# A change to a kernel

A Trainium2 kernel in raw Bass. Each change is traced through the code before it is run; then its result is given, and at the end why.

## The inputs

From the reference program:

~~~python
D_MODEL = 2048
BATCH = 1
SEQ = 256
DEPTH = 1
GRID_W = 64
CTX_LEN = 256
EPS = 1e-6
A_WIDTH = D_MODEL // 2
A_HEAD = 64
A_HEADS = A_WIDTH // A_HEAD
A_DECAY_RANK = 64
A_ICLR_RANK = 64
A_LN_EPS = 64e-5
B_WIDTH = D_MODEL // 2
B_HEADS = 4
B_KEY = B_WIDTH // 2
B_DK = B_KEY // B_HEADS
B_DV = B_WIDTH // B_HEADS
B_GATE_RANK = 16
B_GATE_NORM = 16.0
B_CHUNK = 64
IN_SIZES = (3 * A_WIDTH, A_WIDTH, 2 * A_DECAY_RANK, 2 * A_ICLR_RANK,
            B_KEY, B_KEY, B_WIDTH, B_WIDTH, 2 * B_GATE_RANK, D_MODEL, D_MODEL)
P_IN = 3 * A_WIDTH + A_WIDTH + 2 * A_DECAY_RANK + 2 * A_ICLR_RANK + 2 * B_KEY + 2 * B_WIDTH + 2 * B_GATE_RANK + 2 * D_MODEL
_first_inputs = first_inputs
_narrow_inputs = first_inputs
DEPTH_2 = 2
HEAD_DIM = 128
ROPE_THETA = 10000.0
NORM_EPS = 1e-6
A_HEADS_2 = 8
A_WIDTH_2 = A_HEADS_2 * HEAD_DIM
DIL_CONFIGS = ((128, 1), (512, 4), (2048, 16))
B_VDIM = 2 * HEAD_DIM
B_WIDTH_2 = B_HEADS * B_VDIM
Q_BLOCK = 128
C_HEADS = D_MODEL // HEAD_DIM
def setup_inputs(seed=0):
    out = dict(first_inputs(seed))
    for name, value in second_inputs(seed + 1).items():
        if name != "x":
            out[name + "_2"] = value
    return out
def setup_inputs(seed=0):
    import zlib
    import numpy as np
    out = dict(_drawn_inputs(seed))
    spreads = {}
    factors = {'norm_ab_2': 4.393, 'subln_ab_2': 8.0, 'norm_c_2': 8.0, 'final_norm_2': 2.84}
    for name, (base, spread) in spreads.items():
        noise = np.random.default_rng([zlib.crc32(name.encode()), seed]).standard_normal(out[name].shape)
        drawn = base * np.exp(spread * noise) if base else spread * noise
        out[name] = __import__('jax').numpy.asarray(drawn.astype(out[name].dtype))
    for name, factor in factors.items():
        out[name] = (out[name] * factor).astype(out[name].dtype)
    return out
~~~

## The kernel

This version passes the check below. Parts that the changes do not touch are left out, as marked.

~~~python
import itertools
import math
from contextlib import ExitStack
import concourse.bass as bass
from concourse import mybir
F32 = mybir.dt.float32
F32R = mybir.dt.float32r
ALU = mybir.AluOpType
ACT = mybir.ActivationFunctionType
AX = mybir.AxisListType
P = 128
T = 256
KT = 16
UK = 8
RING = 4
LEAD = 3
# ... lines 17 to 20 left out
PAIRS = 8
# ... lines 22 to 25 left out
U_LORA, U_PAIR, U_GLA, U_MERGE, U_OUT, U_HEAD, U_DIFF = 6, 8, 12, 6, 2, 8, 16
S_LORA = 0
S_PAIR = S_LORA + U_LORA
S_GLA = S_PAIR + U_PAIR * PAIRS
# ... lines 30 to 56 left out
def build(nc, stream, xT, par, pair_par, gk_w, consts, consts2, outT):
    ctx = ExitStack()
    with ctx:
# ... lines 60 to 63 left out
        raw = [sb(f"raw{r}", UK * P).ap().rearrange("p (k n) -> p k n", k=UK) for r in range(RING)]
        whi = [sb(f"whi{r}", UK * P, F32R).ap().rearrange("p (k n) -> p k n", k=UK) for r in range(RING)]
        wlo = [sb(f"wlo{r}", UK * P, F32R).ap().rearrange("p (k n) -> p k n", k=UK) for r in range(RING)]
# ... lines 67 to 106 left out
        hi_done = sem("hi_done")
        lo_done = sem("lo_done")
        unit_used = sem("unit_used")
        def load_unit(sp, slot, unit):
            sp.dma_start(raw[slot].rearrange("p k n -> p (k n)"), stream[bass.ds(unit, 1)].rearrange("a p n -> (a p) n")
                         if not isinstance(unit, int) else stream[unit]).then_inc(raw_in[slot], 16)
        def split_hi(act, slot, s):
# ... lines 114 to 120 left out
            if not isinstance(s, int) or s >= RING:
                act.wait_ge(unit_used, s - (RING - 1))
            nc.scalar.activation(whi[slot], raw[slot], ACT.Copy).then_inc(hi_done, 1)
        def split_lo(pool, slot, s):
            if not isinstance(s, int):
                i, per, k = s
                s = i * per + k
            pool.wait_ge(hi_done, s + 1)
            if not isinstance(s, int) or s >= RING:
                pool.wait_ge(unit_used, s - (RING - 1))
            nc.gpsimd.tensor_tensor(wlo[slot], raw[slot], whi[slot].bitcast(F32), ALU.subtract).then_inc(lo_done, 1)
        def mm_unit(pe, slot, s, out, sel, k0, first, last):
            pe.wait_ge(lo_done, s + 1)
            ins = None
            for k in range(UK):
                mh, ml = ahi[:, sel, k0 + k, :], alo[:, sel, k0 + k, :]
                nc.tensor.matmul(out, whi[slot][:, k, :], mh, start=first and k == 0, stop=False)
                nc.tensor.matmul(out, whi[slot][:, k, :], ml, start=False, stop=False)
                ins = nc.tensor.matmul(out, wlo[slot][:, k, :], mh, start=False, stop=last and k == UK - 1)
            return ins.then_inc(unit_used, 1)
# ... lines 141 to 147 left out
        def mm_wide(pe, slot, s, bank, hl, k0, first, last, tile_ready=None):
            pe.wait_ge(lo_done, s + 1)
            both_parts = ps[:, bank, :].rearrange("p (b t) -> p b t", b=2)
            ins = None
            for k in range(UK):
                if tile_ready is not None:
                    tile_ready(k0 + k)
                nc.tensor.matmul(both_parts, whi[slot][:, k, :], hl[:, :, k0 + k, :], start=first and k == 0, stop=False)
                ins = nc.tensor.matmul(ps[:, bank, 0:T], wlo[slot][:, k, :], hl[:, 0, k0 + k, :], start=False,
                                       stop=last and k == UK - 1)
            return ins.then_inc(unit_used, 1)
# ... lines 159 to 210 left out
        def sp_mod(sp):
            with sp.Fori(1, U_MOD // DEEP) as i:
# ... lines 213 to 216 left out
        def sp_stream(sp):
            for s in range(U_LORA):
                if s >= RING:
                    sp.wait_ge(lo_done, s - RING + 1)
                load_unit(sp, s % RING, U_MOD + s)
        def sp_loop(sp, base, n):
            with sp.Fori(0, n // RING) as i:
                for r in range(RING):
                    sp.wait_ge(lo_done, i * RING + (base + r - RING + 1))
# ... lines 226 to 231 left out
        def dve_cond(dve):
# ... lines 233 to 241 left out
            nc.vector.tensor_tensor(chl[:, :, 2:4], scond, chl[:, :, 0:2].bitcast(F32), ALU.subtract).then_inc(s_clo, 1)
# ... lines 243 to 254 left out
        def pe_mod(pe):
            pe.wait_ge(s_clo, 1)
            pe.wait_ge(s_sel, 1)
            for m in range(U_MOD):
# ... lines 259 to 264 left out
                else:
                    n = SPLIT.index(m)
                    pe.wait_ge(mod_lo, n + 1)
                    for b in range(2):
                        nc.tensor.matmul(ps[0:4, QBANK[q] + b, :], chl[:, k, :], whi[n % RING][:, 4 * b:4 * b + 4, :],
                                         start=k == 0, stop=False, skip_group_check=True)
                    for b in range(2):
                        ins = nc.tensor.matmul(ps[0:2, QBANK[q] + b, :], chl[:, k, 0:2], wlo[n % RING][:, 4 * b:4 * b + 4, :],
# ... lines 273 to 310 left out
        def dve_hl(dve, k):
            for s in range(2):
                dve.wait_ge(s_xn, 2 * k + s + 1)
                dve.wait_ge(s_hhi, 2 * k + s + 1)
                nc.vector.scalar_tensor_tensor(alo[:, s, k, :], xin[:, s, k, :], mod_v[:, k, s:s + 1],
                                               ahi[:, s, k, :].bitcast(F32), ALU.add, ALU.subtract).then_inc(s_hlo, 1)
        def act_mod(act):
            for m in range(U_MOD):
                if m not in PLAIN:
# ... lines 320 to 323 left out
                    nc.scalar.activation(whi[n % RING].rearrange("p k n -> p (k n)"), mraw[m % DEEP], ACT.Copy)\
# ... lines 325 to 351 left out
        def dve_mod(dve):
            def lora_lo(s):
                dve.wait_ge(hi_done, s + 1)
                nc.vector.tensor_tensor(wlo[s], raw[s], whi[s].bitcast(F32), ALU.subtract).then_inc(lo_done, 1)
            for m in range(U_MOD):
                if m not in PLAIN:
# ... lines 358 to 361 left out
                    nc.vector.tensor_tensor(wlo[n % RING].rearrange("p k n -> p (k n)"), mraw[m % DEEP],
                                            whi[n % RING].rearrange("p k n -> p (k n)").bitcast(F32), ALU.subtract)\
# ... lines 364 to 385 left out
        def pool_mod(pool):
            pool.wait_ge(lo_done, 3)
            split_lo(pool, 3, 3)
        s_lcp = sem("s_lcp")
        def pe_lora(pe):
            def step(kt, t, slot, k):
                out = ps[:, 2 + t, :]
                nc.tensor.matmul(out, whi[slot][:, k, :], ahi[:, :, kt, :], start=kt == 0, stop=False)
                nc.tensor.matmul(out, whi[slot][:, k, :], alo[:, :, kt, :], start=False, stop=False)
                return nc.tensor.matmul(out, wlo[slot][:, k, :], ahi[:, :, kt, :], start=False, stop=kt == KT - 1)
            pe.wait_ge(lo_done, 3)
            for k in range(UK):
                pe.wait_ge(s_hlo, 2 * k + 2)
                for t in range(3):
                    ins = step(k, t, t, k)
                    if k == UK - 1:
                        ins.then_inc(unit_used, 1)
                if k == 0:
                    pe_turn(pe, 3)
            for t in range(3):
                pe.wait_ge(lo_done, 4 + t)
# ... lines 407 to 409 left out
                ins.then_inc(unit_used, 1)
        def act_lora(act):
            for s in range(RING, U_LORA + LEAD):
                split_hi(act, s % RING, s)
            act.wait_ge(unit_used, 6)
# ... lines 415 to 417 left out
        def pool_lora(pool):
            for s in range(RING, U_LORA + LEAD):
                split_lo(pool, s % RING, s)
# ... lines 421 to 477 left out
        def pair_unit(j, n):
            return S_PAIR + j * U_PAIR + n
        def sp_pairs(sp):
            for i in range(PAIRS):
                if i < 2:
                    sp.dma_start(params[i], pair_par[i]).then_inc(R["pst_in"].sem, 16)
                for n in range(U_PAIR):
                    s = pair_unit(i, n)
                    sp.wait_ge(lo_done, s - RING + 1)
# ... lines 487 to 505 left out
        def pieces(pe, s, out, sel, k0, per):
            pe.wait_ge(lo_done, s + 1)
            for k in range(UK):
                mh, ml = ahi[:, sel, k0 + k, :], alo[:, sel, k0 + k, :]
                nc.tensor.matmul(out, whi[s % RING][:, k, :], mh, start=k0 + k == 0, stop=False)
                nc.tensor.matmul(out, whi[s % RING][:, k, :], ml, start=False, stop=False)
                ins = nc.tensor.matmul(out, wlo[s % RING][:, k, :], mh, start=False, stop=k0 + k == KT - 1)
                if k == UK - 1:
                    ins.then_inc(unit_used, 1)
                if (k + 1) % per == 0:
                    yield
        def proj(pe, j):
            def tile(n, out, sel, per):
                for u in range(2):
                    yield from pieces(pe, pair_unit(j, n + u), out, sel, UK * u, per)
# ... lines 521 to 558 left out
        def pe_inverse(pe, i, feed):
# ... lines 560 to 644 left out
            for lv in range(1, LEVELS + 1):
                for d in range(2):
                    if lv == 1:
                        R["ev_x"].wait(pe, i * 2 + d + 1)
                    else:
                        R["x_up"].wait(pe, i * 8 + (lv - 2) * 2 + d + 1)
                    apart(pe)
                    for h, a, e, b in cells():
                        m, x = MB[side(b), d, cell(h, a, e)], X[side(b), cell_x(d, h, a, e)]
                        if lv < LEVELS:
                            o = (h * 2 + a) * H
                            ins = nc.tensor.matmul(ps[side(e), 2 + 2 * d + b, o:o + H], m, halved(x, lv, d), start=True, stop=True)
# ... lines 657 to 660 left out
                    if lv > 1 or d:
                        R["xt_ev"].wait(pe, i * 10 + (lv - 1) * 2 + d)
# ... lines 663 to 667 left out
                    beside(2 * (lv - 1) + d)
                    if lv == 1 and d and i:
                        R["dsq"].wait(pe, i)
                        nc.tensor.matmul(ps[:, 0, T:], headw, ytmp, start=True, stop=True).then_inc(R["var_mm"].sem, 1)
                for d in range(2):
                    R["xt_ev"].wait(pe, i * 10 + (lv - 1) * 2 + d + 1)
                    R["y_ev"].wait(pe, i * 10 + (lv - 1) * 2 + d + 1)
                    apart(pe)
                    for h, a, b, e in cells():
                        x = XT[side(e), d, cell(h, a, b)]
                        if lv < LEVELS:
                            y = ((b * 2 + h) * 2 + a) * H
                            ins = nc.tensor.matmul(spaced(ps[side(b), 2 + 2 * d + e, :], lv)[:, :, h * 2 + a, :], x,
                                                   YY[side(e), d, y:y + H].rearrange("p (q m) -> p q m", m=1 << lv),
                                                   start=True, stop=True)
                        else:
                            o = ((h * 2 + a) * 2 + b) * H
                            ins = nc.tensor.matmul(ps[side(e), 2 + 2 * d, o:o + H], YY[side(e), d, cell(h, a, b)],
                                                   halved(x, lv, 1 - d).squeeze(1), start=True, stop=True)
                    ins.then_inc(R["x_mm" if lv < LEVELS else "xtf_mm"].sem, 1)
# ... lines 688 to 789 left out
        def act_hi(act, j, n):
            s = pair_unit(j, n)
# ... lines 792 to 804 left out
        def act_pad_k(act, j):
            act.wait_ge(unit_used, pair_unit(j, 2))
# ... lines 807 to 810 left out
        def act_pad_r(act, j):
            act.wait_ge(unit_used, pair_unit(j, 4))
# ... lines 813 to 815 left out
        def act_pad_v(act, j):
            act.wait_ge(unit_used, pair_unit(j, 6))
# ... lines 818 to 849 left out
        def act_inverse(act, i):
            def turned(lv, d):
                R["t_mm"].wait(act, i * 10 + (lv - 1) * 2 + d + 1)
# ... lines 853 to 855 left out
            act.wait_ge(unit_used, pair_unit(i, 8))
# ... lines 857 to 893 left out
                nc.scalar.activation(tok2[:, 512 * d:512 * d + 512], ps[:, 7, :], ACT.Copy).then_inc(R["kt_ok"].sem, 1)
            act_hi(act, i + 1, 4)
            R["zc"].wait(act, i + 1)
            nc.scalar.activation(zs, zt, ACT.Tanh, scale=0.5).then_inc(R["tz"].sem, 1)
            turned(5, 0)
            R["vt_mm"].wait(act, i + 1)
            nc.scalar.activation(VT, ps[:, 7, :].rearrange("p (c f) -> p c f", c=4), ACT.Copy).then_inc(R["vt_ok"].sem, 1)
            turned(5, 1)
        def act_scan(act, i):
            j = i + 1
            def rhs(q):
                R["rhs_mm"].wait(act, i * 8 + q + 1)
                nc.scalar.activation(RR.rearrange("p (h v) -> p h v", h=2), ps[:, 2:4, 0:C], ACT.Copy)\
                    .then_inc(R["rhs_ev"].sem, 1)
            def solved(q):
                R["u_mm"].wait(act, i * 8 + q + 1)
                nc.scalar.activation(UU.rearrange("p (h v) -> p h v", h=2), ps[:, 2:4, C:2 * C], ACT.Copy)\
                    .then_inc(R["u_ev"].sem, 1)
            if j == PAIRS:
                for q in range(8):
                    rhs(q)
                    solved(q)
                    if q % 2 == 0:
                        act_hi(act, j, 5 + q // 2)
                return
            rhs(0)
            act_pad_k(act, j)
            solved(0)
            act_tanh_w(act, j)
            rhs(1)
            act_hi(act, j, 5)
            solved(1)
            act_tanh_a(act, j)
            rhs(2)
            act_pad_r(act, j)
            act_ksq(act, j)
            solved(2)
            act_hi(act, j, 6)
            rhs(3)
            act_norm_ln(act, j)
            solved(3)
            act_norm_exp(act, j)
            act_exp_neg(act, j)
            rhs(4)
            act_exp(act, j)
            solved(4)
            act_hi(act, j, 7)
            rhs(5)
            act_hi(act, j + 1, 0)
            solved(5)
            rhs(6)
            act_pad_v(act, j)
            solved(6)
            act_hi(act, j + 1, 1)
            rhs(7)
            act_hi(act, j + 1, 2)
            solved(7)
        def act_pairs(act):
            R["pad_zero"].wait(act, 3)
            R["kconst"].wait(act, 3)
            act_hi(act, 0, 3)
            act_tanh_w(act, 0)
            act_hi(act, 0, 4)
            act_tanh_a(act, 0)
            act_hi(act, 0, 5)
            act_exp_neg(act, 0)
            act_exp(act, 0)
            act_pad_k(act, 0)
            act_hi(act, 0, 6)
            act_hi(act, 0, 7)
            act_pad_r(act, 0)
            act_ksq(act, 0)
            act_norm_ln(act, 0)
            act_norm_exp(act, 0)
            act_hi(act, 1, 0)
            act_pad_v(act, 0)
            for i in range(PAIRS):
                act_inverse(act, i)
                act_scan(act, i)
        def pool_pairs(pool):
# ... lines 974 to 982 stand in the diff
            return mask.unsqueeze(1).broadcast_to([P, 8, C])
        def conv(dve, j, pad, ctx_pad, out, done, ready, weights):
            R[ready[0]].wait(dve, ready[1])
            n = 9 if ctx_pad is None else 12
            ox = out[:, 0:T].rearrange("p (y x) -> p y x", y=4)
            for k in range(9):
                win = pad[:, k // 3:k // 3 + 4, k % 3:k % 3 + 64]
                w = weights[:, k:k + 1]
                if k == 0:
                    nc.vector.tensor_scalar(ox, win, w, None, ALU.mult).then_inc(R[done].sem, 1)
                else:
                    R[done].wait(dve, j * n + (k if ctx_pad is None else k + max(0, min(k - 1, 3))))
                    nc.vector.scalar_tensor_tensor(ox, win, w, ox, ALU.mult, ALU.add).then_inc(R[done].sem, 1)
                yield
                if ctx_pad is not None and 1 <= k <= 3:
                    win = ctx_pad[:, k - 1:k + 255]
                    w = weights[:, 2 + k:3 + k]
                    oc = out[:, T:]
                    if k == 1:
                        nc.vector.tensor_scalar(oc, win, w, None, ALU.mult).then_inc(R[done].sem, 1)
                    else:
                        R[done].wait(dve, j * n + 2 * k)
                        nc.vector.scalar_tensor_tensor(oc, win, w, oc, ALU.mult, ALU.add).then_inc(R[done].sem, 1)
                    yield
        def dve_half(dve, j):
            pp = params[j % 2]
            R["pst_in"].wait(dve, j * 16 + 16)
            if j:
                R["ta_ok"].wait(dve, j * 2)
            nc.vector.tensor_scalar(hpar[:, 0:4], pp[:, PP["w0"]:PP["w0"] + 4], 0.5, None, ALU.mult).then_inc(R["hp"].sem, 1)
            nc.vector.tensor_scalar(hpar[:, 4:5], pp[:, PP["k_a"]:PP["k_a"] + 1], 0.5, None, ALU.mult)\
                .then_inc(R["hp"].sem, 1)
            R["hp"].wait(dve, j * 3 + 2)
            nc.vector.tensor_scalar(hpar[:, 5:6], hpar[:, 4:5], -1.0, 1.0, ALU.mult, ALU.add).then_inc(R["hp"].sem, 1)
        def dve_decay(dve, j):
            TW = turns[j % 2]
            R["tw_ok"].wait(dve, j * 2 + 2)
            nc.vector.tensor_scalar(TW, TW, -DECAY / 2, -DECAY / 2, ALU.mult, ALU.add).then_inc(R["logw"].sem, 1)
            R["logw"].wait(dve, j + 1)
            nc.vector.tensor_tensor_scan(CW[:, 0, :], keep, TW[:, 0, :], 0.0, ALU.mult, ALU.add).then_inc(R["cw"].sem, 1)
            nc.vector.tensor_tensor_scan(CW[:, 1, ::-1], keep, TW[:, 1, ::-1], 0.0, ALU.mult, ALU.add)\
                .then_inc(R["cw"].sem, 1)
        def dve_conv_k(dve, j):
            yield from conv(dve, j, padk, padc, kc, "conv_k", ("pad_k", j * 2 + 2), params[j % 2][:, PP["k"]:PP["k"] + 9])
        def dve_conv_r(dve, j):
            yield from conv(dve, j, padr, None, rc, "conv_r", ("pad_r", j + 1), params[j % 2][:, PP["r"]:PP["r"] + 9])
        def dve_conv_v(dve, j):
            if j:
                R["vt_mm"].wait(dve, j)
            yield from conv(dve, j, padk, padc, vc, "conv_v", ("pad_v", j * 2 + 2), params[j % 2][:, PP["v"]:PP["v"] + 9])
        def dve_keys(dve, j):
            pp = params[j % 2]
            R["conv_k"].wait(dve, j * 12 + 12)
            nc.vector.tensor_scalar(kkn, kc, pp[:, PP["k_k"]:PP["k_k"] + 1], None, ALU.mult).then_inc(R["kk"].sem, 1)
        def dve_norm_k(dve, j):
            R["rsn"].wait(dve, j + 1)
            R["kk"].wait(dve, j + 1)
            nc.vector.tensor_tensor(kkn, kkn, halves[j % 2], ALU.mult).then_inc(R["kkn_ok"].sem, 1)
        def dve_beta(dve, j):
            R["kkn_ok"].wait(dve, j + 1)
            R["ta_ok"].wait(dve, j * 2 + 2)
            if j:
                R["bt_mm"].wait(dve, 2 * j)
            nc.vector.scalar_tensor_tensor(BE, TA, 1.0, kkn.unsqueeze(1).broadcast_to([P, 2, 512]), ALU.add, ALU.mult)\
                .then_inc(R["be1"].sem, 1)
        def dve_kd(dve, j):
            R["hp"].wait(dve, j * 3 + 3)
            R["be1"].wait(dve, j + 1)
            nc.vector.tensor_scalar(TA, TA, hpar[:, 4:5], hpar[:, 5:6], ALU.mult, ALU.add).then_inc(R["kd"].sem, 1)
        def dve_keyed(dve, j):
            R["exps"].wait(dve, j * 2 + 1)
            R["be1"].wait(dve, j + 1)
            nc.vector.scalar_tensor_tensor(BE, BE, 0.5, KA, ALU.mult, ALU.mult).then_inc(R["be_ok"].sem, 1)
        def dve_keyed_ways(dve, j):
            R["kd"].wait(dve, j + 1)
            nc.vector.tensor_tensor(TA, TA, kc.unsqueeze(1).broadcast_to([P, 2, 512]), ALU.mult).then_inc(R["kd2"].sem, 1)
        def dve_scaled_keys(dve, j):
            R["kd2"].wait(dve, j + 1)
            R["be_ok"].wait(dve, j + 1)
            nc.vector.tensor_tensor(KA, KA, TA, ALU.mult).then_inc(R["ka_ok"].sem, 1)
# ... lines 1063 to 1065 left out
            R["exps"].wait(dve, j * 2 + 2)
            R["kkn_ok"].wait(dve, j + 1)
            for d in range(2):
                at, before = (slice(1, C), slice(0, C - 1)) if d == 0 else (slice(0, C - 1), slice(1, C))
                nc.vector.scalar_tensor_tensor(eight(AL[:, d, :])[:, :, at], eight(CW[:, d, :])[:, :, before], -1.0,
                                               k8[:, :, at], ALU.mult, ALU.mult).then_inc(R["ar_ok"].sem, 1)
                edge = slice(0, 1) if d == 0 else slice(C - 1, C)
                nc.vector.tensor_scalar(eight(AL[:, d, :])[:, :, edge], k8[:, :, edge], -1.0, None, ALU.mult)\
                    .then_inc(R["ar_ok"].sem, 1)
        def dve_rho(dve, j):
            DECS = decays[j % 2]
            R["conv_r"].wait(dve, j * 9 + 9)
            nc.vector.tensor_tensor(halves[j % 2].rearrange("p (d t) -> p d t", d=2), CW[:, :, 0:T],
                                    rc.unsqueeze(1).broadcast_to([P, 2, T]), ALU.mult).then_inc(R["rho_ok"].sem, 1)
            ends = eight(CW[:, 0, :])[:, :, C - 1]
            nc.vector.tensor_copy(DECS[:, 0:4, 0], ends[:, 4:8]).then_inc(R["dec_ok"].sem, 1)
            nc.vector.tensor_copy(DECS[:, 4:8, 0], ends[:, 0:4]).then_inc(R["dec_ok"].sem, 1)
            nc.vector.tensor_copy(DECS[:, :, 1], eight(CW[:, 1, :])[:, ::-1, 0]).then_inc(R["dec_ok"].sem, 1)
        def dve_bonus_in(dve, j):
            R["kd2"].wait(dve, j + 1)
            if j:
                R["bonus_mm"].wait(dve, j)
            nc.vector.tensor_tensor(bon, TA[:, 0, 0:T], TA[:, 1, 0:T], ALU.add).then_inc(R["bon1"].sem, 1)
            R["bon1"].wait(dve, j + 1)
            R["conv_r"].wait(dve, j * 9 + 9)
            nc.vector.scalar_tensor_tensor(bon, bon, params[j % 2][:, PP["r_k"]:PP["r_k"] + 1], rc, ALU.mult, ALU.mult)\
                .then_inc(R["bon_ok"].sem, 1)
        def dve_ysum(dve, i):
            R["ys1"].wait(dve, i + 1)
            nc.vector.tensor_tensor(ysum, ps[:, 7, 0:T], ysum, ALU.add).then_inc(R["ys_ok"].sem, 1)
        def dve_ydev(dve, i, bank=0):
            R["mean_mm"].wait(dve, i + 1)
            nc.vector.scalar_tensor_tensor(ydev, ps[:, bank, 0:T], -1.0 / C, ysum, ALU.mult, ALU.add)\
                .then_inc(R["dev_ok"].sem, 1)
        def dve_gated(dve, i):
            pp = params[i % 2]
            R["rsv"].wait(dve, i + 1)
            R["dev_ok"].wait(dve, i + 1)
            nc.vector.scalar_tensor_tensor(ydev, ydev, pp[:, PP["ln_g"]:PP["ln_g"] + 1], yrs, ALU.mult, ALU.mult)\
                .then_inc(R["y1"].sem, 1)
            R["y1"].wait(dve, i + 1)
            R["bonp_ok"].wait(dve, i + 1)
            nc.vector.scalar_tensor_tensor(ydev, ydev, pp[:, PP["ln_b"]:PP["ln_b"] + 1], bonp, ALU.add, ALU.add)\
                .then_inc(R["y2"].sem, 1)
            R["y2"].wait(dve, i + 1)
            R["z_ok"].wait(dve, i + 1)
            nc.vector.scalar_tensor_tensor(YA[:, i, :], ydev, 0.5, zs, ALU.mult, ALU.mult).then_inc(R["pair_done"].sem, 1)
        def go(gen, n):
            for _ in range(n):
                next(gen, None)
        def dve_inverse(dve, i, conv_v):
            X = turns[1 - i % 2].rearrange("p d t -> p (d t)")
            X_heads = X.rearrange("p (h a d t) -> p h d a t", h=2, a=2, d=2)
            X_ways = X.rearrange("p (c d t) -> p d c t", d=2, c=4)
            def one_head(h):
                return slice(2 * h * P, 2 * h * P + 2 * P)
            def masked(out, bank, h, mask, signal):
                nc.vector.tensor_tensor(out[:, :, one_head(h)].rearrange("p d (c t) -> p d c t", c=4),
                                        ps[:, bank, :].rearrange("p (d c t) -> p d c t", d=2, c=4),
                                        mask.unsqueeze(2).broadcast_to([P, 2, 4, C]), ALU.mult).then_inc(R[signal].sem, 1)
            def queried(h):
                R["prod_q"].wait(dve, i * 2 + h + 1)
                nc.vector.tensor_tensor(BKR[:, 512 * h:512 * h + 512].rearrange("p (d x t) -> p d x t", d=2, x=4),
                                        ps[:, 7, :].rearrange("p (d x t) -> p d x t", d=2, x=4),
                                        incl.unsqueeze(2).broadcast_to([P, 2, 4, C]), ALU.mult)\
                    .then_inc(R["ev_q"].sem, 1)
            if i:
                dve_ysum(dve, i - 1)
            R["prod_b"].wait(dve, i + 1)
            masked(MB, 2, 0, strict, "ev_mb")
            masked(MB, 3, 1, strict, "ev_mb")
            R["prod_a"].wait(dve, i + 1)
            for h in range(2):
                nc.vector.tensor_tensor(X_heads[:, h], ps[:, 4 + h, :].rearrange("p (d a t) -> p d a t", d=2, a=2),
                                        one.unsqueeze(2).broadcast_to([P, 2, 2, P]), ALU.mult).then_inc(R["ev_x1"].sem, 1)
            R["ev_x1"].wait(dve, i * 2 + 2)
            for d in range(2):
                x = X_ways[:, d].rearrange("p c (e t) -> p c e t", e=2)
                nc.vector.tensor_tensor(x, x, eye.unsqueeze(1).unsqueeze(1).broadcast_to([P, 4, 2, C]), ALU.add)\
                    .then_inc(R["ev_x"].sem, 1)
# ... lines 1146 to 1151 stand in the diff
            for lv in range(1, LEVELS + 1):
                for d in range(2):
                    R["y_mm"].wait(dve, i * 10 + (lv - 1) * 2 + d + 1)
                    if lv < LEVELS:
                        nc.vector.tensor_tensor(YY[:, d, 0:T].rearrange("p (b c t) -> p b c t", b=2, c=4),
                                                ps[:, 2 + 2 * d:4 + 2 * d, 0:P].rearrange("p b (c t) -> p b c t", c=4),
                                                merge[:, lv - 1, d].unsqueeze(1).unsqueeze(1).broadcast_to([P, 2, 4, H]),
                                                ALU.mult).then_inc(R["y_ev"].sem, 1)
                    else:
                        nc.vector.tensor_tensor(YY[:, d, :].rearrange("p (c b t) -> p b c t", c=4, b=2),
                                                ps[:, 2 + 2 * d:4 + 2 * d, 0:T].rearrange("p b (c t) -> p b c t", c=4),
                                                last[:, d].unsqueeze(1).unsqueeze(1).broadcast_to([P, 2, 4, C]), ALU.mult)\
                            .then_inc(R["y_ev"].sem, 1)
                    if lv == 1 and d == 0:
                        R["prod_k"].wait(dve, i * 2 + 1)
                        masked(MK, 7, 0, strict, "ev_mk")
                    elif lv == 2 and d == 0:
# ... lines 1169 to 1174 stand in the diff
                    R["tz"].wait(dve, i + 1)
                    nc.vector.scalar_tensor_tensor(zs, zs, 1.0, zt, ALU.add, ALU.mult).then_inc(R["z_ok"].sem, 1)
                for d in range(2):
                    if lv < LEVELS:
                        R["x_mm"].wait(dve, i * 8 + (lv - 1) * 2 + d + 1)
                        x = X_ways[:, d].rearrange("p c (q two m) -> p c q two m", two=2, m=1 << lv)[:, :, :, d, :]
                        up = spaced(ps[:, 2 + 2 * d:4 + 2 * d, :].rearrange("p e t -> p (e t)"), lv)[:, :, 0:4, :]
                        nc.vector.tensor_tensor(x, up.rearrange("p q c m -> p c q m"), x, ALU.add).then_inc(R["x_up"].sem, 1)
                    else:
                        R["xtf_mm"].wait(dve, i * 2 + d + 1)
                        xt = halved(XT[:, d, :], lv, 1 - d)
                        nc.vector.tensor_tensor(xt, ps[:, 2 + 2 * d, 0:T].rearrange("p (c t) -> p c t", t=H), xt,
                                                ALU.add).then_inc(R["xtf"].sem, 1)
                if lv == 1:
                    R["prod_k"].wait(dve, i * 2 + 2)
                    masked(MK, 7, 1, strict, "ev_mk")
                    go(conv_v, 1)
                elif lv == 2:
                    queried(1)
                    go(conv_v, 2)
                elif lv == 3:
                    if i:
                        dve_gated(dve, i - 1)
                    go(conv_v, 2)
                elif lv == 4:
                    if i + 1 < PAIRS:
# ... lines 1201 to 1206 stand in the diff
                conv_k, conv_r, conv_v = dve_conv_k(dve, j), dve_conv_r(dve, j), dve_conv_v(dve, j)
            def state(q):
                R["s_mm"].wait(dve, i * 7 + q + 1)
                nc.vector.tensor_tensor(ST[:, (q + 1) % 2], ps[:, 4:6, 0:C],
                                        decays[i % 2][:, q, :].unsqueeze(2).broadcast_to([P, 2, C]), ALU.mult)\
                    .then_inc(R["st_ok"].sem, 1)
            R["dec_ok"].wait(dve, i * 3 + 3)
            if j == PAIRS:
                for q in range(7):
                    state(q)
                return None
            go(conv_k, 5)
            state(0)
            go(conv_k, 7)
# ... lines 1221 to 1227 stand in the diff
            dve_norm_k(dve, j)
            dve_beta(dve, j)
            dve_kd(dve, j)
# ... lines 1231 to 1252 stand in the diff
            dve_keyed(dve, 0)
            dve_kd(dve, 0)
            dve_keyed_ways(dve, 0)
            dve_scaled_keys(dve, 0)
            dve_bonus_in(dve, 0)
            conv_v = dve_conv_v(dve, 0)
            for i in range(PAIRS):
                dve_inverse(dve, i, conv_v)
                if i == PAIRS - 1:
                    dve_gate_weights(dve, 0)
                conv_v = dve_scan(dve, i)
        place[0] = 2048
        YB = area(KT // 2 * T).rearrange("p (k t) -> p k t", t=T)
        VF = area(1024)
        GL = area(1024).rearrange(dd, d=2)
        GE = area(1024).rearrange(dd, d=2)
        GC = area(1024).rearrange(dd, d=2)
        QD = area(512).rearrange(dd, d=2)
        KI = area(512).rearrange(dd, d=2)
        KS = area(1024).rearrange(dd, d=2)
        VTG = area(1024).rearrange("p (c f) -> p c f", c=4)
        KST = area(1024).rearrange("p (d c f) -> p d c f", d=2, c=4)
        AT = area(512).rearrange("p (d c t) -> p d c t", d=2, c=2)
        SG = area(1024).rearrange("p (b d v) -> p b d v", b=2, d=2)
        zg = area(512)
        sqg = area(512)
        rsg = area(256)
        DEC = area(16).rearrange("p (d c) -> p d c", d=2)
        gkw_all, gkw, gbias = kck, pad0[:, 0:256], pad0[:, 256:260]
        gmask = cns[:, CN["gmask"]].rearrange("p (d t) -> p d t", d=2)
        names = ("gw_in=16 gw_ok:2 gk_mm:2 vf_ok:2 gabs:2 gexp:1 gln:1 gl1:2 gl2:1 gc:2 dif:2 eq:1 ekn:1 eks:1 dec:2 "
                 "qd_ok:1 ki_ok:1 ks_ok:1 att_mm:1 at_ok:2 vt_mm:1 vt_ok:1 kst_mm:1 kst_ok:1 ds_mm:7 "
                 "st_ok:14 o_step:3 o_mm:1 tz:2 z_ok:2 sq:1 ms_mm:1 lns:1 rs:1 y1:2 head_done:1 const=6")
        free.extend(((mod_used, U_MOD), (mod_hi, len(SPLIT)), (mod_lo, len(SPLIT)), (s_sq, KT), (s_sqmm, KT), (s_xn, 2 * KT),
                     (s_hhi, 2 * KT), (s_hlo, 2 * KT), (s_turn, 4), (s_rowa, 4), (s_rowb, 4), (s_mod, 4), (s_gm, 2), (s_par, 32),
                     (s_x, 16), (s_silu, 1), (s_cond, 2), (s_chi, 1), (s_clo, 1), (s_sel, 1), (s_ms, 1), (s_root, 1),
                     (s_rstd, 1), (s_lcp, 3)))
        free.extend((handle, U_MOD // DEEP * 16) for handle in mraw_in)
        retire(R)
        G = counts("g", names, GH)
        y16 = W[:, 0:KT * T].rearrange("p (k t) -> p k t", k=KT)
        Y_PARTS = (slice(0, 4), slice(4, 8), slice(8, 12), slice(12, 14), slice(14, 16))
        def q_held(i):
            return ps[:, 4, T:] if i else ps[:, 0, 0:T]
        def z_held(i, n):
            return ps[:, 0, T:] if i == 0 and n == 0 else ps[:, 4, T * n:T * n + T]
        def y_high(act, n):
            k = Y_PARTS[n]
            nc.scalar.activation(ahi[:, 1, k, :], y16[:, k, :], ACT.Copy).then_inc(M["yhi"].sem, 1)
        def y_low(dve, n):
            k = Y_PARTS[n]
            M["yhi"].wait(dve, n + 1)
            nc.vector.tensor_tensor(alo[:, 1, k, :], y16[:, k, :], ahi[:, 1, k, :].bitcast(F32), ALU.subtract)\
                .then_inc(M["ylo"].sem, 1)
        def pe_gates(pe, i):
            G["gw_ok"].wait(pe, 2 * i + 2)
            for d in range(2):
                nc.tensor.matmul(ps[:, 5 + d, :], gkw[0:32, P * d:P * d + P], LG[:, :], start=True, stop=True)\
                    .then_inc(G["gk_mm"].sem, 1)
        def pe_gla_first(pe, feed):
            def fill(n):
                for _ in range(n):
                    next(feed)
            fill(4)
            R["ys1"].wait(pe, PAIRS)
            pe_gates(pe, 0)
            R["ys_ok"].wait(pe, PAIRS)
            nc.tensor.matmul(ps[:, 3, 0:T], headw, ysum, start=True, stop=True).then_inc(R["mean_mm"].sem, 1)
            fill(4)
            R["dsq"].wait(pe, PAIRS)
            nc.tensor.matmul(ps[:, 3, T:], headw, ytmp, start=True, stop=True).then_inc(R["var_mm"].sem, 1)
            for _ in feed:
                pass
            R["lnv"].wait(pe, PAIRS)
        def pe_gla(pe, feed):
            for i in range(GH):
                def tile(k, out, sel):
                    mm_tile(pe, S_GLA, i, U_GLA, k, out, sel)
                def next_v(u):
                    s = S_GLA + (i + 1) * U_GLA + u
# ... lines 1333 to 1413 left out
        def act_gla(act):
            for i in range(GH):
# ... lines 1416 to 1419 left out
                def values(n):
                    act.wait_ge(unit_used, S_GLA + i * U_GLA + (2, 10)[n])
# ... lines 1422 to 1464 left out
                act.wait_ge(unit_used, S_GLA + i * U_GLA + 12)
# ... lines 1466 to 1486 left out
        def pool_gla(pool):
            with pool.Fori(0, GH) as i:
                for k in range(U_GLA):
                    split_lo(pool, (S_GLA + k + LEAD) % RING, (i, U_GLA, S_GLA + k + LEAD))
# ... lines 1491 to 1500 left out
        def dve_gla(dve):
# ... lines 1502 to 1506 left out
            for i in range(GH):
# ... lines 1508 to 1514 left out
                nc.vector.tensor_tensor(GL, GL, GE, ALU.subtract).then_inc(G["gl2"].sem, 1)
# ... lines 1516 to 1521 left out
                for d in range(2):
                    g3 = GC[:, d, :].rearrange("p (c t) -> p c t", t=C)
                    e = C - 1 if d == 0 else 0
                    nc.vector.tensor_tensor(KS[:, d, :].rearrange("p (c t) -> p c t", t=C),
                                            g3[:, :, e:e + 1].broadcast_to([P, 8, C]), g3, ALU.subtract)\
# ... lines 1527 to 1530 left out
                dve.wait_ge(unit_used, i * U_GLA + (S_GLA + 4))
# ... lines 1532 to 1534 left out
                dve.wait_ge(unit_used, i * U_GLA + (S_GLA + 8))
# ... lines 1536 to 1584 left out
        def act_ysplit(act):
            split_hi(act, (S_MERGE + LEAD) % RING, S_MERGE + LEAD)
# ... lines 1587 to 1589 left out
            split_hi(act, (S_MERGE + 1 + LEAD) % RING, S_MERGE + 1 + LEAD)
# ... lines 1591 to 1610 left out
        def pe_merge(pe):
            G["z_ok"].wait(pe, 2 * GH)
            G["st_ok"].wait(pe, GH * 14)
            with pe.Fori(0, KT // 2) as i:
# ... lines 1615 to 1630 left out
        def act_merge(act):
            with act.Fori(0, KT // 2) as i:
                def hi(*ks):
                    for k in ks:
                        split_hi(act, (S_MERGE + k + LEAD) % RING, (i, 12, S_MERGE + k + LEAD))
                for n in range(2):
                    k = U_MERGE * n
                    bank = 4 - 4 * n
                    act.wait_ge(unit_used, i * 12 + (S_MERGE + k + 2))
# ... lines 1640 to 1642 left out
                    act.wait_ge(unit_used, i * 12 + (S_MERGE + k + 4))
# ... lines 1644 to 1651 left out
        def pool_stream(pool, base, n):
            with pool.Fori(0, n // RING) as i:
                for k in range(RING):
                    split_lo(pool, (base + k + LEAD) % RING, (i, RING, base + k + LEAD))
        def sp_merge(sp):
            with sp.Fori(0, KT // 2) as i:
                for r in range(2 * U_MERGE):
                    sp.wait_ge(lo_done, i * (2 * U_MERGE) + (S_MERGE + r - RING + 1))
# ... lines 1660 to 1675 left out
        def dve_merge(dve):
            with dve.Fori(0, KT // 2) as i:
                for n in range(2):
# ... lines 1679 to 1690 left out
                    dve.wait_ge(unit_used, i * 12 + (S_MERGE + U_MERGE * n + 6))
# ... lines 1692 to 1702 left out
                    nc.vector.tensor_tensor(mlo[:, nsl, :].rearrange("p a t -> p (a t)"), mx[:, n, :],
                                            mhi[:, nsl, :].rearrange("p a t -> p (a t)").bitcast(F32), ALU.subtract)\
# ... lines 1705 to 1711 left out
        def out_phase(name, base, gate, hl, ready, gain, width, split, act_then):
# ... lines 1713 to 1716 left out
            def pe_(pe):
# ... lines 1718 to 1729 left out
                with pe.Fori(1, KT // 4) as j:
                    body(j * 2)
                    body(j * 2 + 1)
            def act_(act):
                def hi(i, k):
                    split_hi(act, (base + k + LEAD) % RING, (i, RING, base + k + LEAD))
# ... lines 1736 to 1756 left out
                last = S_END - LEAD - base
# ... lines 1758 to 1768 left out
            def pool_(pool):
                if base == S_OUT3:
                    pool_stream(pool, base, U_OUT * KT - RING)
                    for s in range(S_END - RING + LEAD, S_END):
                        split_lo(pool, s % RING, s)
                else:
                    pool_stream(pool, base, U_OUT * KT)
            def dve_(dve):
                nc.vector.memset(ps[:, 7, 0:width], 0.0).then_inc(N["acc"].sem, 1)
                def pair(i, last=False):
                    for n in range(2):
                        dve.wait_ge(unit_used, i * RING + (base + n + 3))
# ... lines 1781 to 1793 left out
                        if split:
                            done.wait(dve, i * 2 + n + 1)
                            N["hhi"].wait(dve, i * 2 + n + 1)
                            nc.vector.scalar_tensor_tensor(alo[:, 0, gsl, :].rearrange("p a t -> p (a t)"), x, gain[:, gsl],
                                                           ahi[:, 0, gsl, :].rearrange("p a t -> p (a t)").bitcast(F32),
                                                           ALU.mult, ALU.subtract).then_inc(N["hlo"].sem, 1)
# ... lines 1800 to 1808 left out
                with dve.Fori(0, KT // 2 - 1) as i:
# ... lines 1810 to 1891 left out
        def dve_lam(dve):
            L["lex"].wait(dve, 1)
            nc.vector.tensor_tensor(lamv[:, 4:5], lamv[:, 3:4], lamv[:, 2:3], ALU.subtract).then_inc(L["d"].sem, 1)
# ... lines 1895 to 1929 left out
        def head_phase(name, base, heads, maskname, y0, out, ready, scale, pe_between, residual):
# ... lines 1931 to 1933 left out
            def pe_(pe):
# ... lines 1935 to 1969 left out
                with pe.Fori(0, heads - 1) as i:
                    body(i, True)
                body(heads - 1, False)
            def act_(act):
                with act.Fori(0, heads) as i:
                    def hi(*ks):
                        for k in ks:
                            split_hi(act, (base + k + LEAD) % RING, (i, U_HEAD, base + k + LEAD))
                    for b in range(2):
                        act.wait_ge(unit_used, i * U_HEAD + (base + 2 * b + 2))
# ... lines 1980 to 1988 left out
                    act.wait_ge(unit_used, i * U_HEAD + (base + 6))
# ... lines 1990 to 1996 left out
                    act.wait_ge(unit_used, i * U_HEAD + (base + 8))
# ... lines 1998 to 2009 left out
            def dve_(dve):
                def body(i, first=False):
# ... lines 2012 to 2050 left out
                    dve.wait_ge(unit_used, i * U_HEAD + (base + 8))
# ... lines 2052 to 2064 left out
                    nc.vector.tensor_tensor(alo[:, 1, nsl, :].rearrange("p a t -> p (a t)"), yv,
                                            ahi[:, 1, nsl, :].rearrange("p a t -> p (a t)").bitcast(F32), ALU.subtract)\
                        .then_inc(A["done"].sem, 1)
                body(0, True)
                with dve.Fori(1, heads) as i:
# ... lines 2070 to 2081 left out
        def diff_phase(name, base, heads, y0, scale):
# ... lines 2083 to 2089 left out
            def pe_(pe):
# ... lines 2091 to 2141 left out
                with pe.Fori(0, heads - 1) as i:
                    body(i, True)
                body(heads - 1, False)
            def act_(act):
                with act.Fori(0, heads) as i:
                    def hi(*ks):
                        for k in ks:
                            split_hi(act, (base + k + LEAD) % RING, (i, U_DIFF, base + k + LEAD))
                    def turned(n):
                        act.wait_ge(unit_used, i * U_DIFF + (base + 2 * n + 2))
# ... lines 2152 to 2157 left out
                    def copied(held, n):
                        act.wait_ge(unit_used, i * U_DIFF + (base + 2 * n + 2))
# ... lines 2160 to 2205 left out
            def dve_(dve):
                with dve.Fori(0, heads) as i:
# ... lines 2208 to 2270 left out
                    nc.vector.tensor_tensor(alo[:, 1, nsl, :].rearrange("p a t -> p (a t)"), yv2,
                                            ahi[:, 1, nsl, :].rearrange("p a t -> p (a t)").bitcast(F32), ALU.subtract)\
# ... lines 2273 to 2483 left out
~~~

## The check

Each version is built for the chip and then run in the instruction-level simulator with its race detector on. The run must end, and the outputs must be finite and agree with the reference within bounds. A version can fail by a data race, a semaphore race, a deadlock, NaN or inf, wrong values, a read of memory that it has not written, or a refusal by the build. The simulator fills memory that was never written with NaN and refuses most reads of bytes that still belong to an earlier tile.

## Change 1, to the kernel above

~~~diff
--- before.py
+++ after.py
@@ -974,9 +974,12 @@
             nc.gpsimd.memset(padk, 0.0).then_inc(R["pad_zero"].sem, 1)
             nc.gpsimd.memset(padr, 0.0).then_inc(R["pad_zero"].sem, 1)
             nc.gpsimd.memset(padc, 0.0).then_inc(R["pad_zero"].sem, 1)
-            with pool.Fori(0, PAIRS) as i:
-                for k in range(U_PAIR):
-                    split_lo(pool, (S_PAIR + k + LEAD) % RING, (i, U_PAIR, S_PAIR + k + LEAD))
+            pool.wait_ge(lo_done, pair_unit(PAIRS, LEAD))
+        def dve_lo(dve, j, n):
+            s = pair_unit(j, n)
+            dve.wait_ge(hi_done, s + 1)
+            dve.wait_ge(unit_used, s - (RING - 1))
+            nc.vector.tensor_tensor(wlo[s % RING], raw[s % RING], whi[s % RING].bitcast(F32), ALU.subtract).then_inc(lo_done, 1)
         def eight(v):
             return v.rearrange("p (c t) -> p c t", c=8)
         def bc8(mask):
@@ -1146,6 +1149,8 @@
             if i:
                 dve_ydev(dve, i - 1)
             else:
+                dve_lo(dve, 1, 1)
+                dve_lo(dve, 1, 2)
                 dve_rho(dve, 0)
                 R["rho_ok"].wait(dve, 1)
                 R["dec_ok"].wait(dve, 3)
@@ -1169,6 +1174,8 @@
                         queried(0)
                     elif lv == 3:
                         go(conv_v, 2)
+                if lv == 2 and i + 1 < PAIRS:
+                    dve_lo(dve, i + 1, 3)
                 if lv == 4:
                     go(conv_v, 3)
                 elif lv == LEVELS:
@@ -1201,6 +1208,8 @@
                         dve_half(dve, i + 1)
             R["bonus_mm"].wait(dve, i + 1)
             nc.vector.tensor_tensor(bonp, ps[:, 0, 0:T], vc[:, 0:T], ALU.mult).then_inc(R["bonp_ok"].sem, 1)
+            if i + 1 < PAIRS:
+                dve_lo(dve, i + 1, 4)
         def dve_scan(dve, i):
             j = i + 1
             if j < PAIRS:
@@ -1221,7 +1230,9 @@
             dve_keys(dve, j)
             state(1)
             dve_decay(dve, j)
+            dve_lo(dve, j, 5)
             state(2)
+            dve_lo(dve, j, 6)
             go(conv_r, 7)
             state(3)
             go(conv_r, 2)
@@ -1231,22 +1242,33 @@
             state(4)
             dve_keyed(dve, j)
             dve_keyed_ways(dve, j)
+            dve_lo(dve, j, 7)
             state(5)
             dve_alpha(dve, j)
             dve_scaled_keys(dve, j)
+            dve_lo(dve, j + 1, 0)
             state(6)
             dve_rho(dve, j)
             dve_bonus_in(dve, j)
+            dve_lo(dve, j + 1, 1)
+            dve_lo(dve, j + 1, 2)
             return conv_v
         def dve_pairs(dve):
             nc.vector.memset(kst_[:, 0:1], 1e-12).then_inc(R["kconst"].sem, 1)
             nc.vector.memset(kst_[:, 1:2], LN_EPS).then_inc(R["kconst"].sem, 1)
             nc.vector.memset(kst_[:, 2:3], 1.0).then_inc(R["kconst"].sem, 1)
             dve_half(dve, 0)
+            dve.wait_ge(lo_done, pair_unit(0, LEAD))
+            dve_lo(dve, 0, 3)
+            dve_lo(dve, 0, 4)
+            dve_lo(dve, 0, 5)
             dve_decay(dve, 0)
+            dve_lo(dve, 0, 6)
             go(dve_conv_k(dve, 0), 13)
             dve_keys(dve, 0)
+            dve_lo(dve, 0, 7)
             go(dve_conv_r(dve, 0), 10)
+            dve_lo(dve, 1, 0)
             dve_norm_k(dve, 0)
             dve_alpha(dve, 0)
             dve_beta(dve, 0)
~~~

### Trace

1. The diff, in order.
 - `pool_pairs`: the `Fori` of 64 `split_lo` calls goes. One `pool.wait_ge(lo_done, pair_unit(PAIRS, LEAD))` replaces it.
 - New `dve_lo(dve, j, n)`: waits `hi_done` and `unit_used`, reads `raw` and `whi`, writes `wlo`, increments `lo_done`.
 - `dve_inverse`: (1,1) and (1,2) when i is 0; (i+1,3) at level 2; (i+1,4) at the end.
 - `dve_scan`: (j,5), (j,6), (j,7), then (j+1,0), (j+1,1), (j+1,2).
 - `dve_pairs`: a wait on `lo_done`, then (0,3) to (0,7) and (1,0).

2. Is every unit split once and in order? S_PAIR = 6, U_PAIR = 8, S_GLA = 70. The old loop covered units 9 to 72.
 - Prologue: (0,3) to (0,7) are 9 to 13, and (1,0) is 14.
 - Inverse 0: 15, 16, then 17 at level 2 and 18 at the end.
 - Scan 0 (j = 1): 19, 20, 21, then (2,0) to (2,2) = 22 to 24.
 - Inverse 3 gives (4,3) = 41 and (4,4) = 42; scan 3 gives 43 to 48.
 - Scan 6 (j = 7) ends with (8,2) = 72. Inverse 7 is guarded by `i + 1 < PAIRS`, and scan 7 returns at `if j == PAIRS`.
 - The sum is 6 + 2 + 7·8 = 64. The level-2 call stands outside the inner `for d`, so it runs once per inverse.

3. Handoffs of `lo_done`. `pool_lora` ends at unit 8, so Pool leaves the count at 9. DVE waits `pair_unit(0, LEAD)` = 9 before its first new increment. Pool then waits `pair_unit(8, 3)` = 73, reached by unit 72. `pool_gla` begins at S_GLA + LEAD = 73. Two engines increment the semaphore, but never with increments unordered between them, so each threshold still names one unit.

4. Data ordering. For unit 12, `wlo[0]` was last written by Pool for unit 8. PE waited `lo_done` 9, used it and raised `unit_used` to 9, and DVE waits `unit_used` 9. For unit 73, Pool overwrites what DVE wrote for unit 69 after `unit_used` 70. `raw` and `whi` are read after `hi_done` s + 1. SP refills `raw` only after `lo_done, s - RING + 1`. All of these are chained by semaphores attached to the producing instructions.

5. Is the operand form legal? The instruction is the one in `lora_lo`: two SBUF inputs over all 128 partitions, F32R output. Both inputs start at partition 0, so the mixed-quadrant hang in the Trainium skill's VectorE page does not arise. Each `dve_lo` writes `wlo`, which no printed pair-phase DVE instruction reads, so no same-engine read-after-write is added.

6. Removing Pool makes DVE block in order, so the prologue must be tested for a cycle. ACT runs `hi(0,3)`, tanh_w, `hi(0,4)`, tanh_a, `hi(0,5)`, exp_neg, exp, pad_k, `hi(0,6)`, `hi(0,7)`.
 - Its opening waits on `kconst` and `pad_zero` are met by memsets issued ahead of the new waits.
 - Could exp_neg need the decay that DVE has not reached? (0,3) to (0,5) need only hi calls ahead of exp_neg, and `dve_decay(dve, 0)` precedes (0,6).
 - pad_k waits `unit_used` 8, and units 6 and 7 were split by Pool.
 - `conv_k` and `dve_keys` precede (0,7), while ACT's `hi(0,7)` precedes its ksq.
 - (1,0) needs norm_exp first on ACT; that follows from ksq, whose keys are already made. `dve_norm_k` comes later and is not needed by it.

 The prologue closes on the printed order.

7. Scan, j = 1, against `act_scan`.
 - (1,5) = unit 19 follows `state(1)`. ACT issues `hi(j,5)` before `solved(1)`, so the solve that feeds this state comes after that split.
 - (1,6) = 20 follows `state(2)`; `hi(j,6)` comes right after `solved(2)`. Its `unit_used` 17 is covered by pad_r's wait on `pair_unit(1,4)` = 18.
 - (1,7) = 21 needs `unit_used` 18, also covered by pad_r. ACT reaches it after `solved(4)`; its norm and exponent inputs (`dve_keys`, `dve_decay`) are earlier on DVE.
 - (2,0) = 22 follows `state(5)`; `hi(j+1,0)` precedes `solved(5)`.
 - (2,1) = 23 needs `unit_used` 20, which pad_v already demands.
 - (2,2) = 24 needs `rhs(7)`. That rests on `state(6)`, which DVE has finished.

 The raw loads need `lo_done` four units back, always earlier in DVE's list.

8. Could PE wait for one of these units before the state matmul that DVE waits for? Unit (j,7) comes after `state(4)`. The printed ACT waits put the v units (j,4) and (j,5) complete only by pad_v after `rhs(6)`, which suggests (j,6) and (j,7) fall late in the scan. The exact PE order is left out, so this is support and not proof.

9. Inverse. (i+1,4) is at the very end of DVE's inverse. ACT's printed `act_hi(act, i + 1, 4)` precedes `tz`, which DVE already awaits at level 5. That closes its hi side.
 - (i+1,3): for i = 0, unit 17 needs `unit_used` 14, exactly the printed `act.wait_ge(unit_used, pair_unit(i, 8))`. Its `hi` lies in omitted lines. A cycle would need that call to sit behind `turned(3, 0)`, whose input depends on the level-2 `x_up` after this split.
 - (1,1) and (1,2) need `unit_used` 12 and 13, below that same 14. Their hi calls are also omitted; they must precede `turned(2, 0)` and any ACT step that needs `rho_ok`. All three must come before the printed `hi(i+1,4)`, but nothing shows how much earlier.
 - `hi(i+1,4)` needs only unit (i+1,0) finished by PE near level 5, so PE should not need (i+1,3) at level 2.

10. Last trip. In pair 7 ACT runs `act_hi(8, 4)` and (8,5) to (8,8) ahead for GLA. Units 73 onward are Pool's again, and Pool was released at `lo_done` 73 by scan 6. DVE therefore owes no split in inverse 7 or scan 7, and the new `lo_done` wait does not hold Pool behind them.

11. Weighing. Counts, ownership of `lo_done`, buffer reuse and operand legality close on printed lines. The riskiest new access is the level-2 write of `wlo` by `dve_lo(dve, i + 1, 3)`. Its data side is closed by `dve.wait_ge(unit_used, s - (RING - 1))`. What remains is a deadlock through the unprinted places of hi calls 1 to 3 in `act_inverse` and of the PE feed. The printed waits show their resources ready early, and every printed position agrees with the new DVE order. The forecast is a pass, with deadlock as the alternative.

Verdict before the run: it passes the check (chance of passing: 73 in 100).

### Result

The version passed the check. It also gave the right result on a Trainium2 chip.

## Why change 1 passed

A near version failed with a semaphore race:

~~~text
SemaphoreRace: Pool (I-732) increments semaphore 106:lo_done from 73 to 74 and is not ordered after SP (I-21043)'s wait for it >= 72, which can be met by DVE (I-5715) (incremented it to 72) and also by this update: on hardware the wait may pass after either.
~~~

From that version to this one:

~~~diff
--- before.py
+++ after.py
@@ -975,4 +975,5 @@
             nc.gpsimd.memset(padr, 0.0).then_inc(R["pad_zero"].sem, 1)
             nc.gpsimd.memset(padc, 0.0).then_inc(R["pad_zero"].sem, 1)
+            pool.wait_ge(lo_done, pair_unit(PAIRS, LEAD))
         def dve_lo(dve, j, n):
             s = pair_unit(j, n)
@@ -1258,4 +1259,5 @@
             nc.vector.memset(kst_[:, 2:3], 1.0).then_inc(R["kconst"].sem, 1)
             dve_half(dve, 0)
+            dve.wait_ge(lo_done, pair_unit(0, LEAD))
             dve_lo(dve, 0, 3)
             dve_lo(dve, 0, 4)
~~~

`lo_done` is one counter that two engines raise in turn: DVE up to 3 (`lora_lo`, before `pool.wait_ge(lo_done, 3)`), Pool from there up to 9, and now DVE for units 9 to 72 and Pool again from unit 73. A wait such as `sp.wait_ge(lo_done, s - RING + 1)` names a unit only if the increments come in unit order. That rule follows from the code's counting; the message reports one wait for which that order is not ensured.

The handoff back to Pool is where the near version broke. In `pool_gla`, `split_lo` for unit 73 waits only for `hi_done` 74 and `unit_used` 70. Neither proves that DVE has split units 71 and 72. The near version lacks `pool.wait_ge(lo_done, pair_unit(PAIRS, LEAD))`, and the message names exactly this: Pool's increment from 73 to 74 could also satisfy SP's wait for 72, which DVE's increment was meant to meet. A reload of the slot could then start before DVE had read it; that reload is the likely one for unit 75, over unit 71.

With the line, Pool raises nothing until the count is 73, so 72 has already been reached by DVE. In the kernel before the change, Pool alone did the splits of units 9 to 72 and went on in `pool_gla`, so no handoff existed there. `dve.wait_ge(lo_done, pair_unit(0, LEAD))` guards the opposite handoff at 9; its removal alone was not run.

The trace in hindsight. The forecast was right. Step 3 decided it: it found both new handoffs, at 9 and at 73, and the two waits that order them. The counts hold on recount: 6 + 2 + 8·7 = 64 splits, covering units 9 to 72. Step 8 rested on the unprinted PE order, and step 9 on the unprinted places of hi calls 1 to 3 in `act_inverse`; its remark that PE "should not need (i+1,3) at level 2" was a guess. The pass settles that neither closes a cycle in this build, and the chip run gave the right result too. Step 11 named the level-2 write as riskiest, whereas the near run shows the handoff at 73 failing once its wait is gone.

To carry over. When increments of one counting semaphore move from one engine to another, check at each handoff that the new engine's first increment is ordered after the old engine's last one, as a wait for the old engine's final count ensures, or else after every wait that it could wrongly meet; at the handoff at 73, waits on other semaphores did not supply either order.
